# A change to a kernel

A Trainium2 kernel in raw Bass. Each change is traced through the code before it is run; then its result is given, and at the end why.

## The inputs

From the reference program:

~~~python
D_MODEL = 1024
BATCH = 1
SEQ = 256
DEPTH = 2
GRID_W = 64
CTX_LEN = 256
D_MIX = 1024
HEAD_DIM = 64
EPS = 1e-6
A_GROUPS = 4
A_WIDTH = A_GROUPS * HEAD_DIM
CHUNK = 128
B_HEADS = 8
B_KV_HEADS = 2
B_GROUP = B_HEADS // B_KV_HEADS
B_WIDTH = B_HEADS * HEAD_DIM
B_KV_WIDTH = B_KV_HEADS * HEAD_DIM
Q_BLOCK = 128
ATTN_SCALE = HEAD_DIM ** -0.5
ROPE_THETA = 10000.0
HALF_ROT = HEAD_DIM // 2
ROPE_FREQS = HALF_ROT // 2
C_HEADS = 4
C_WIDTH = C_HEADS * HEAD_DIM
M_CHUNK = 128
F_BIAS_LO = 3.0
F_BIAS_HI = 6.0
SPLIT_SIZES = (A_WIDTH, A_WIDTH, A_WIDTH,
               B_WIDTH, B_KV_WIDTH, B_KV_WIDTH, B_WIDTH,
               C_WIDTH, C_WIDTH, C_WIDTH, C_WIDTH, C_WIDTH, 4 * C_HEADS)
D_IN = 3 * A_WIDTH + 2 * B_WIDTH + 2 * B_KV_WIDTH + 5 * C_WIDTH + 4 * C_HEADS
N_MIXERS = 2
N_A_LAYERS = (DEPTH + 1) // 2
N_B_LAYERS = DEPTH // 2
ATTN_SCALE_2 = HEAD_DIM ** -0.5
A_DILATED = ((128, 1), (512, 4), (2048, 16))
A_N_GROUPS = 3
B_HEADS_2 = D_MODEL // HEAD_DIM
def setup_inputs(seed=0):
    out = dict(first_inputs(seed))
    for name, value in second_inputs(seed + 1).items():
        if name != "x":
            out[name + "_2"] = value
    return out
def setup_inputs(seed=0):
    import zlib
    import numpy as np
    out = dict(_drawn_inputs(seed))
    spreads = {}
    factors = {'b_ada': 4.506,
     'g_norm': 5.502,
     'b_s': 8.0,
     'g_q': 8.0,
     'g_k': 8.0,
     'g_head': 8.0,
     'norm_mix_2': 8.0,
     'norm_ffn_2': 4.813,
     'rel_bias_2': 4.696,
     'a_q_norm_2': 8.0,
     'a_k_norm_2': 8.0,
     'b_f_bias_2': 8.0,
     'b_q_norm_2': 8.0,
     'b_k_norm_2': 8.0,
     'router_group_b_2': 7.751,
     'router_expert_b_2': 8.0}
    for name, (base, spread) in spreads.items():
        noise = np.random.default_rng([zlib.crc32(name.encode()), seed]).standard_normal(out[name].shape)
        drawn = base * np.exp(spread * noise) if base else spread * noise
        out[name] = __import__('jax').numpy.asarray(drawn.astype(out[name].dtype))
    for name, factor in factors.items():
        out[name] = (out[name] * factor).astype(out[name].dtype)
    return out
~~~

## The kernel

This version passes the check below. Parts that the changes do not touch are left out, as marked.

~~~python
from contextlib import ExitStack
import numpy as np
import concourse.bass as bass
from concourse import mybir
F32 = mybir.dt.float32
F32R = mybir.dt.float32r
ALU = mybir.AluOpType
ACT = mybir.ActivationFunctionType
AX = mybir.AxisListType
D = 1024
KB = D // 128
T = 4
# ... lines 13 to 19 left out
D_IN = 3344
AU, AV, AZ, BQ, BK, BV, BZ, CQ, CK, CV, CO, CZ, CG = 0, 256, 512, 768, 1280, 1408, 1536, 2048, 2304, 2560, 2816, 3072, 3328
# ... lines 22 to 24 left out
N_EXP = 16
CONV = 3
# ... lines 27 to 30 left out
MOE_ITEMS = [(0, 0), (0, 1)] + [it for x in range(1, N_EXP) for it in ((x, 0), (x, 1), (x - 1, 2))] + [(N_EXP - 1, 2)]
# ... lines 32 to 46 left out
def max_steps(group):
    t0, blocks, _ = group
# ... lines 49 to 52 left out
        for half in range(2):
# ... lines 54 to 60 left out
        for kind, layer, c in MODS_BEHIND[0].get(n, ()):
# ... lines 62 to 68 left out
    for n, (lo, hi) in enumerate(CHUNKS):
        chunk("win", 1, lo, hi)
        for kind, layer, c in MODS_BEHIND[1].get(n, ()):
# ... lines 72 to 76 left out
    for half in range(2):
# ... lines 78 to 94 left out
def build(nc, A, out):
    es = ExitStack()
    with es:
        def sb(name, cols, rows=128):
# ... lines 99 to 104 left out
        XT = sb("XT", KB * 512).rearrange("p (k n) -> p k n", k=KB)
        p_at = nc.sbuf_base
        Pf = sb("P", T * D_IN)
        P = Pf.rearrange("p (t d) -> p t d", t=T)
# ... lines 109 to 122 left out
        GRf = sb("GR", 2 * D)
        GR = GRf.rearrange("p (s d) -> p s d", s=2)
# ... lines 125 to 145 left out
        Ef = sb("E", 2 * 768)
        E = Ef.rearrange("p (a n) -> p a n", a=2)
# ... lines 148 to 162 left out
        ps = es.enter_context(nc.psum_tensor("ps", [128, 4096], F32))[:, :]
        hankel = nc.dram_tensor("hankel", [2, 3, 48, HANKEL], F32).ap()
        def bank(b, lo=0, hi=512):
            return ps[:, b * 512 + lo:b * 512 + hi]
# ... lines 167 to 182 left out
        decay, wk, inter, expm = (args[:, 32 * n:32 * n + 32] for n in range(4))
        den = sm(8)
        gtmp = sm(64)
# ... lines 186 to 192 left out
        def S(name):
            if name not in sem:
                sem[name] = es.enter_context(nc.semaphore(name))
            return sem[name]
# ... lines 197 to 214 left out
            def up(self, name, k=1):
                self.n[name] = self.n.get(name, 0) + k
                return self.n[name]
            def at(self, name):
                return self.n.get(name, 0)
# ... lines 220 to 222 left out
        index = {}
# ... lines 224 to 248 left out
        for n, it in enumerate(flat):
            kind = it[0]
            if kind == "ada":
                ada_items += 1
                released.append(("ada_used", ada_items))
                continue
            if kind == "ada2":
                dve_items += 1
                released.append(("dve_freed", dve_items))
                continue
            first = len(it) < 5 or it[4] == 0
            if kind == "win":
                if first:
                    units += T if it[1] == 0 or CTX_LAST[CHUNKS.index(it[2:4])] else 2
                    if it[1] == 0:
                        released.append(("win_used", 7 * CHUNKS.index(it[2:4]) + 4))
                        continue
            elif kind in ("awin", "bwin"):
# ... lines 267 to 271 left out
                continue
            elif kind == "bwf":
                units += 2
            elif kind in ("wout", "awout", "bwout"):
# ... lines 276 to 280 left out
                released.append(("outp", outs + tiles - 1 if it[2] == 0 else outs))
                continue
            else:
                released.append(("w_lo", 48 * it[1] + MOE_ITEMS.index(it[2:4]) + 1))
                continue
            released.append(("proj", units))
        def used(n):
            r = released[n]
            return [(S(name), value) for name, value in (r if isinstance(r, list) else [r])]
        ADA_ORDER = [(0, ch) for ch in range(4)] + [it[1:] for n in range(7) for it in MODS_BEHIND[0].get(n, ())]
        def ada_index(l, ch):
            return ADA_ORDER.index((l, ch))
# ... lines 293 to 298 left out
        def unit_moe(i, x, t):
            return 20 * i + MOE_UNITS.index((x, t)) + 1
        def conv_used(i, m):
            x, part = MOE_ITEMS[m]
            if part == 1:
                return "moe_gu", unit_moe(i, x, PLACES[EXPERTS[x][0]][-1])
            return "w_used", 31 * i + sum(p != 1 for _, p in MOE_ITEMS[:m + 1])
        GI = Pf[:, 13092:13096].bitcast(mybir.dt.int32)
        PM = GR[:, 1, 512:1024].rearrange("p (n t j) -> p n t j", n=2, t=2)
        PMT = GR[:, 1, 0:512].rearrange("p (n t j) -> p n t j", n=2, t=2)
        YG = Pf[:, 4096:6144].rearrange("p (n d) -> p n d", n=2)
        block = es.enter_context(nc.Block())
        @block.sync
        def _(sp):
            def free(n):
                for s_, value in used(n):
                    sp.wait_ge(s_, value)
            def load(dst, src):
                sp.dma_start(dst, src).then_inc(S(rows_sem), 16)
# ... lines 318 to 340 left out
            while n < len(flat):
                if flat[n][0] != "moe":
# ... lines 343 to 350 left out
                    continue
# ... lines 352 to 403 left out
        def win_block(q):
# ... lines 405 to 407 left out
            cols = slice((k % 4) * w, (k % 4) * w + w)
# ... lines 409 to 412 left out
        ident_r, causal, both = rounded[:, 0:128], [rounded[:, 128:256], rounded[:, 256:384]], rounded[:, 384:400]
# ... lines 414 to 463 left out
        def act_block2(act, c, link, norm, transposed_rows, evict, from_dve, rstd_small, exponentials, row_sums, row_logs, gate_rows_out, s_):
# ... lines 465 to 469 left out
            def high_of(item_kind, chunks, first, n, k):
# ... lines 471 to 476 left out
                if q >= 4:
                    name, value = released_block(q - 4)
                    act.wait_ge(S(name), value)
# ... lines 480 to 485 left out
            def qkv(item_kind, chunks, first, gain, beside=None):
# ... lines 487 to 494 left out
                def out(kind, dst, t):
                    if kind == "v":
                        evict(dst[:, t, :], lambda b: b)
                    else:
                        u = c.up("evict") - 1
                        act.wait_ge(S("proj"), u + 1)
                        s_.activation(PTf[:, 512 * t:512 * t + 512], bank(u % 4), ACT.Copy)
                        s_.activation(Ef[:, 512 * t:512 * t + 512], bank(u % 4), ACT.Square).then_inc(S("evict"), 1)
# ... lines 503 to 538 left out
            def moe(i):
                norm(LAT, lambda s: A2[:, i, 1, :], lambda s: M2[:, i, 24:32])
                first = index[("moe", i, 0, 0)]
                def high(m):
# ... lines 543 to 545 left out
                    if m >= CONV:
                        name, value = conv_used(i, m - CONV)
                        act.wait_ge(S(name), value)
# ... lines 549 to 552 left out
                def sorted_tokens(half):
# ... lines 554 to 560 left out
                    s_.activation(XP[:, 0, ks], XT[:, ks, 0:256], ACT.Copy).then_inc(S("x_hi"), 1)
# ... lines 562 to 568 left out
                s_.activation(GR[:, 1, 0:512], bank(2), ACT.Copy).then_inc(S("perm_T_sb"), 1)
# ... lines 570 to 607 left out
        def dve_block2(dve, c, invert_rstd, link, to, tt, ts, from_act, from_pe, ada_ops, ada_cols, pending, mods, norm, row_max, split_max, columns_of, out_proj, v):
# ... lines 609 to 625 left out
            def qkv(item_kind, chunks, first, mod=None, beside={}):
# ... lines 627 to 631 left out
                for n in range(len(chunks) + 1):
                    if before in ("q", "k"):
                        for t in range(2):
                            dve.wait_ge(S("evict"), c.up("evict"))
# ... lines 636 to 673 left out
            def moe(i):
# ... lines 675 to 689 left out
                mx, sm_, gw, w, v1, v2, e1, place = (r2(1) for _ in range(8))
# ... lines 691 to 708 left out
                to("d2p", tt(hot, hot, bc(w, 4), ALU.is_equal))
# ... lines 710 to 734 left out
                to("d2p", tt(GR[:, 1, 512:1024].rearrange("p (m j) -> p m j", m=4), rows(bank(2, 0, 128), 4),
# ... lines 736 to 743 left out
                def sorted_tokens(half):
                    for k in range(4 * half + 1, 4 * half + 4, 2):
                        dve.wait_ge(S("px"), 8 * i + k + 1)
                        v.tensor_scalar(XT[:, k, 0:256], bank(k, 0, 256), A2[:, i, 1, k:k + 1], M2[:, i, 24 + k:25 + k],
                                        ALU.mult, ALU.add).then_inc(S("px_dve"), 1)
                    dve.wait_ge(S("x_hi"), 2 * i + half + 1)
                    ks = slice(4 * half, 4 * half + 4)
                    tt(XP[:, 1, ks], XT[:, ks, 0:256], XP[:, 0, ks].bitcast(F32), ALU.subtract).then_inc(S("x_lo"), 1)
# ... lines 752 to 755 left out
                link(v.reduce_sum(place, q, AX.X))
                link(tt(q, rows(W4, 2), bc(place, 4), ALU.is_equal))
# ... lines 758 to 764 left out
                link(tt(ig, hot1, hot2, ALU.add))
                g4 = g16.rearrange("p (t s e) -> p t s e", t=2, s=4)
                link(tt(g4[:, 0], bc(q[:, 0], 4), rows(ig[:, 0], 4), ALU.mult))
                to("d2p", tt(g4[:, 1], bc(q[:, 1], 4), rows(ig[:, 1], 4), ALU.mult))
                low(1)
# ... lines 770 to 775 stand in the diff
                        dve.wait_ge(S("moe_exp"), n)
                        h_, col = Ef[:, 256 * u:256 * u + 256], 16 * t + 4 * s + e
                        link(v.scalar_tensor_tensor(h_, h_, 1.0, bank(u, 0, 256), ALU.add, ALU.mult))
                        v.scalar_tensor_tensor(h_, h_, GT[:, col:col + 1], bank(u, 256, 512), ALU.mult, ALU.mult
                                               ).then_inc(S("moe_hid"), 1)
                    if x + 1 < N_EXP:
                        low(MOE_ITEMS.index((x + 1, 1)))
                    low(MOE_ITEMS.index((x, 2)))
                    for t, u, n in us:
                        dve.wait_ge(S("moe_hT"), n)
                        h_ = slice(256 * u, 256 * u + 256)
                        tt(HP[:, 1, h_], bank(u, 0, 256), HP[:, 0, h_].bitcast(F32), ALU.subtract
# ... lines 788 to 802 stand in the diff
                        x = X[:, 2 + t, 512 * n:512 * n + 512]
                        ins = tt(x, x, bank(2 * t + n), ALU.add)
                        if n == 0:
                            link(ins)
                    to("x_tile", ins)
# ... lines 808 to 815 left out
            def finals(p, b):
                dve.wait_ge(S("pv"), c.at("pv"))
                for i in range(2):
                    o, s = slice(64 * i, 64 * i + 64), slice(64 - 64 * i, 128 - 64 * i)
                    link(v.reciprocal(RINV2[o, :], b[s, 256 * i:256 * i + 256]))
                for i in range(2):
                    o = slice(64 * i, 64 * i + 64)
# ... lines 823 to 895 left out
            dve.wait_ge(S("evict"), c.up("evict", 2))
# ... lines 897 to 914 left out
        def pe_block2(pe, c, mm, tp, ada, norm_by_tile, unit, project, from_dve, head, max_rows_transposed, row_bank, gate_rows, out_proj, gate_sets):
# ... lines 916 to 920 left out
            def qkv(item_kind, chunks, first, x, mod=False, beside={}):
                before = None
                for n in range(len(chunks)):
                    us = [c.up("proj") - 1 for _ in range(2)]
                    pe.wait_ge(S("evict"), us[1] - 3)
                    for k in range(8):
# ... lines 927 to 931 left out
                        for t in range(2):
                            ins = passes(bank(us[t] % 4), lambda s: YP[:, s, k, 128 * t:128 * t + 128],
                                         lambda s: b[:, s], k == 0, k == 7)
                            if k == 7:
                                ins.then_inc(S("proj"), 1)
# ... lines 937 to 954 left out
                pe.wait_ge(S("evict"), c.at("proj"))
# ... lines 956 to 959 left out
            def moe(i):
# ... lines 961 to 983 left out
                for k in range(KB):
                    if k == 4:
                        pe.wait_ge(S("gate_rows_sb"), 3 + 2 * i + 2)
# ... lines 987 to 991 left out
                for n in range(2):
                    for t in range(2):
                        ins = tp(bank(2, 256 * n + 128 * t, 256 * n + 128 * t + 128), PM[:, n, t, :])
                ins.then_inc(S("perm_T"), 1)
                def sorted_gates():
                    from_dve()
# ... lines 998 to 1003 left out
                def ready(x, part):
                    m = MOE_ITEMS.index((x, part))
# ... lines 1006 to 1021 left out
                def transposes(x):
                    for t in PLACES[EXPERTS[x][0]]:
                        u = 2 * (x % 2) + t
                        pe.wait_ge(S("moe_hid"), unit_moe(i, x, t))
                        for f in range(2):
                            ins = tp(bank(u, 128 * f, 128 * f + 128), Ef[:, 256 * u + 128 * f:256 * u + 128 * f + 128])
                        ins.then_inc(S("moe_T"), 1)
                def down(x):
                    w = ready(x, 2).rearrange("p s (f n) -> p s f n", f=2)
                    first_, last = {0: 0, 1: 0}, {0: N_EXP - 3, 1: N_EXP - 1}
                    for t in PLACES[EXPERTS[x][0]]:
                        u = 2 * (x % 2) + t
                        pe.wait_ge(S("h_lo"), unit_moe(i, x, t))
                        for n in range(2):
# ... lines 1036 to 1040 left out
                            if x == N_EXP - 1:
                                ins.then_inc(S("moe_y"), 1)
                    if x < N_EXP - 1:
                        ins.then_inc(S("w_used"), 1)
                gate_up(0, 0)
                sorted_gates()
                gate_up(0, 1)
                for x in range(1, N_EXP):
                    gate_up(x, 0)
# ... lines 1050 to 1065 stand in the diff
                    for i in range(2):
                        mm(bank(b + i, lo, hi), q[head(i), idx, 128 * t:128 * t + 128], k[head(i), idx, 0:hi - lo],
                           start=(t == 0), stop=False)
                more(b).then_inc(S("row_scores"), 1)
            def transposed_scores(q, k, idx, u, p, more):
                for lo, hi, kb in ((0, 256, 0), (256, 384, 1)):
                    for i in range(2):
                        mm(bank(2 * (u % 2) + i, lo, hi), k[head(i), idx, 128 * kb:128 * kb + 128],
                           q[head(i), idx, 128 * kb:256], start=(kb == 0), stop=False)
# ... lines 1075 to 1078 left out
            def values(chain, heads, u, b, start, stop):
                for i, h in enumerate(heads):
                    for kb, (lo, hi) in enumerate(((0, 256), (256, 384))):
                        ins = mm(b[:, 256 * i + 128 * kb:256 * i + 256], values_and_ones(chain(kb), h, i),
                                 PB2[:, u % 2, i, lo:hi], start=(start and i == 0 and kb == 0),
                                 stop=(stop and i == 1 and kb == 1))
                ins.then_inc(S("pv"), 1)
            def dilated_attention(half):
# ... lines 1087 to 1107 left out
                def values_of(u):
# ... lines 1109 to 1112 left out
                    values(lambda kb: DV[:, kb, g], (2 * p, 2 * p + 1), u, bank(4 + p % 2), g == 0, g == 2)
# ... lines 1114 to 1224 left out
        def mlstm_units(l):
            return [(j, d) for j in range(4) for d in range(2) if j >= 2 or l == 0]
        def from_states(l, n):
            return 6 * l + sum(j > 0 for j, _ in mlstm_units(l)[:n + 1])
# ... lines 1229 to 1234 left out
        YB = [AU, AU + 128, BQ, BQ + 128, BQ + 256, BQ + 384, CO, CO + 128]
        @block.gpsimd
        def _(pool):
# ... lines 1238 to 1247 left out
            def high(q):
# ... lines 1249 to 1252 left out
                if q >= 4:
                    name, value = win_block_used(q - 4)
                    pool.wait_ge(S(name), value)
# ... lines 1256 to 1281 left out
        def _(act):
# ... lines 1283 to 1307 left out
            act.dma_start(Pf[0:33, 5000:5000 + 3 * HANKEL], A["bucket_onehot"]).then_inc(S("oh_in"), 16)
# ... lines 1309 to 1365 left out
            def first_layer_rows(scale, shift):
                def high(k):
                    act.wait_ge(S("xt_act" if k % 2 == 0 else "xt_dve"), k // 2 + 1)
                    s_.activation(XH[:, k], XT[:, k], ACT.Copy).then_inc(S("xt_hi"), 1)
# ... lines 1370 to 1381 left out
            def evict(dst, src):
                u = c.up("evict") - 1
                act.wait_ge(S("proj"), u + 1)
                s_.activation(dst, src(bank(u % 4)), ACT.Copy).then_inc(S("evict"), 1)
            def from_dve():
                act.wait_ge(S("d2a"), c.up("d2a"))
# ... lines 1388 to 1458 left out
            def block1(l):
# ... lines 1460 to 1480 left out
                act.wait_ge(S("evict"), c.at("evict"))
# ... lines 1482 to 1496 left out
            def gate_rows_out(n):
                for s in range(n):
                    act.wait_ge(S("gate_rows"), c.up("gate_rows"))
                    s_.activation(GR[:, s, :], ps[:, 2048 + 1024 * s:3072 + 1024 * s], ACT.Copy
                                  ).then_inc(S("gate_rows_sb"), 1)
# ... lines 1502 to 1506 left out
        def _(dve):
# ... lines 1508 to 1512 left out
            def to(name, ins):
                ins.then_inc(S(name), 1)
                dve.wait_ge(S(name), c.up(name))
            def tt(out_, a, b, op):
                return v.tensor_tensor(out_, a, b, op)
# ... lines 1518 to 1613 left out
            def first_layer_rows(scale, shift):
                def low(k):
                    dve.wait_ge(S("xt_hi"), k + 1)
                    tt(XL[:, k], XT[:, k], XH[:, k].bitcast(F32), ALU.subtract).then_inc(S("xt_lo"), 1)
# ... lines 1618 to 1744 left out
            def attention_block1(l, gate_exponents):
# ... lines 1746 to 1764 left out
                def finals(g):
                    t0, _, kv = groups[g]
                    dve.wait_ge(S("pv"), c.at("pv"))
                    to("o_used", v.tensor_copy(P[:, t0:t0 + 2, BQ + 256 * kv:BQ + 256 * kv + 256],
# ... lines 1769 to 1778 left out
                for g, (_, blocks, _) in enumerate(groups):
                    for kb in range(blocks):
# ... lines 1781 to 1789 left out
                        if kb == 0 and g > 0:
# ... lines 1791 to 1802 left out
                    columns_of("ada2", 0, ch, bank(6 + c.at("ada") % 2, 0, 8))
            def out_proj(tiles, side, behind=None):
                dve.wait_ge(S("gate_rows_sb"), c.up("gate_rows_sb", len(set(side(t) for t in tiles))))
                for t in tiles:
                    for n in range(2):
                        u = c.up("outp") - 1
                        dve.wait_ge(S("outp"), u + 1)
                        x = X[:, t, n * 512:n * 512 + 512]
                        to("outp_used", tt(Ef[:, 0:512], bank(u % 4), GR[:, side(t), n * 512:n * 512 + 512], ALU.mult))
                        ins = tt(x, x, Ef[:, 0:512], ALU.add)
                        if n == 0:
                            link(ins)
                    to("x_tile", ins)
                    (behind or (lambda t: invert_rstd([t])))(t)
            def twice_inverted(t):
                y = XS[:, t - 2, :]
# ... lines 1819 to 1828 left out
            def block1(l):
# ... lines 1830 to 1834 left out
                for k, (lo, hi) in enumerate(CHUNKS):
# ... lines 1836 to 1838 left out
                    if k == 6 and l == 1:
                        ada_cols()
                        to("d2p", v.memset(gtmp[:, 0:1], 0.0))
# ... lines 1842 to 1844 left out
                    dve.wait_ge(S("evict"), c.up("evict", units))
                    if before[1]:
                        ada_sums(3 + k, before[1])
                    if k == 6 and l == 0:
                        mods("ada", 1)
                        to("d2p", v.memset(gtmp[:, 0:1], 0.0))
# ... lines 1851 to 1860 left out
                to("d2p", tt(Z, LI, BB[:, 0:32], ALU.subtract))
                from_pe()
                to("d2p", v.tensor_copy(Ef[:, 0:512], bank(4)))
                n = len(L)
                from_pe()
                for g in range(4):
                    src = ps[:, 5 * 512 + g * 256:5 * 512 + g * 256 + 64 * n].rearrange("p (t d) -> p t d", t=n)
                    u = P[:, L[0]:L[0] + n, AU + 64 * g:AU + 64 * g + 64]
                    link(v.scalar_tensor_tensor(u, src, VA[:, VBS + 4 * l + g:VBS + 4 * l + g + 1], u,
                                                ALU.add, ALU.mult))
                y = P[:, L[0]:L[0] + n, AU:AV]
                link(tt(y, y, P[:, L[0]:L[0] + n, AZ:BQ], ALU.mult))
                from_pe()
                to("d2p", v.reduce_max(zmax, bank(7, 64, 192)[0:32, :], AX.X))
# ... lines 1875 to 1877 left out
                for q in range(8):
                    if q % 4 >= 2 or l == 0:
# ... lines 1880 to 1882 left out
                        to("d2p", tt(z4, src, rows(mask[q // 4], 4), ALU.add))
                        link(v.reduce_max(MX[:, 4 * q:4 * q + 4], z4, AX.X))
                def gate_exponents():
# ... lines 1886 to 1896 left out
                    link(tt(q3(inter), mj, q3(MT), ALU.subtract))
                    link(tt(expm, BB[:, 0:32], MT, ALU.add))
                    link(ts(NMT, MT, -1.0))
                    to("d2a", ts(expm, expm, -1.0))
                attention_block1(l, gate_exponents)
                if l == 1:
                    mods("ada2", 0)
# ... lines 1904 to 1910 stand in the diff
                to("d2a", v.memset(gtmp[:, 0:1], 0.0))
                from_pe()
                for k in range(4):
                    y = P[:, L[0]:L[0] + n, BQ + 128 * k:BQ + 128 * k + 128]
                    ins = tt(y, y, bank(k, 0, 128 * n).rearrange("p (t n) -> p t n", t=n), ALU.mult)
                    if k < 3:
                        link(ins)
                to("d2p", ins)
# ... lines 1919 to 1924 left out
                link(tt(x3, x3, P[:, L[0]:L[0] + n, CZ:CG], ALU.mult))
                y = P[:, L[0]:L[0] + n, CO:CZ]
                to("d2p", tt(y, y, x3, ALU.mult))
                out_proj(L, lambda t: 0 if t >= 2 else 1, twice_inverted if l == 1 else None)
                c.up("evict", 14)
            def by_half(n, width):
                return ps[:, 1024 * (n % 2):1024 * (n % 2) + 1024].rearrange("p (r c) -> p r c", r=2)[:, :, 0:2 * width] \
                    .rearrange("p r (a n) -> p r a n", a=2)
            def head_sums(l, tiles):
                x3 = P[:, 0 if l == 0 else 2:T, CQ:CK]
# ... lines 1935 to 1939 left out
            def states(l):
                d5 = decay.rearrange("p (d j a r) -> p r j d a", d=2, j=4, a=2)
                for r in range(2):
                    o = slice(64 * r, 64 * r + 64)
# ... lines 1944 to 1952 left out
            def mlstm(l):
                units = mlstm_units(l)
# ... lines 1955 to 1959 left out
                def scaled_state(n):
# ... lines 1961 to 1963 left out
                    dve.wait_ge(S("from_state"), from_states(l, n))
                    q = 4 * d + j
                    e = PTf[:, 260 * (n % 2):260 * (n % 2) + 260].rearrange("p (a r n) -> p r a n", a=2, r=2)
                    to("inter", tt(e, by_half(n, 65), bc(inter[:, 4 * q:4 * q + 4].rearrange("p (a r) -> p r a", a=2), 65),
# ... lines 1968 to 1974 left out
                    to("num_used", tt(e, e, num, ALU.add) if j else v.tensor_copy(e, num))
# ... lines 1976 to 2014 left out
        def _(pe):
            c = Count()
            mm = nc.tensor.matmul
            def tp(o, i):
                n = i.shape[0]
                return nc.tensor.transpose(o, i, ident[0:n, 0:n])
# ... lines 2021 to 2024 left out
            tp(bank(6, 128, 224), vrows[0:96, 256:384]).then_inc(S("vec_T"), 1)
# ... lines 2026 to 2035 left out
            def ada_rows(l, ch):
                a = ada_index(l, ch)
                for half in range(2):
                    n = index[("ada", l, 512 * ch, 512 * ch + 512, half)]
# ... lines 2040 to 2056 left out
            def norm(tiles, blocks=range(KB)):
                for k in blocks:
                    for t in tiles:
                        if k == 0:
                            pe.wait_ge(S("xs"), c.up("xs"))
                        ins = tp(bank(k, 128 * t, 128 * t + 128), XS[:, t, 128 * k:128 * k + 128])
                    ins.then_inc(S("xs_T"), 1)
                if k == KB - 1:
# ... lines 2065 to 2068 left out
            def norm_by_tile(tiles):
                complete = c.up("x_tile", len(tiles))
                def transposes(t, blocks):
                    for k in blocks:
                        ins = tp(bank(k, 128 * t, 128 * t + 128), XS[:, t, 128 * k:128 * k + 128])
                        if t == tiles[-1]:
                            ins.then_inc(S("xs_T"), 1)
                for t in tiles[:-1]:
                    pe.wait_ge(S("xs"), c.up("xs"))
                    transposes(t, range(4, KB))
# ... lines 2079 to 2082 left out
                transposes(tiles[-1], range(KB))
                pe.wait_ge(S("xt_act"), c.up("xt_act", 4))
                pe.wait_ge(S("xt_dve"), c.up("xt_dve", 4))
            def unit(fill):
                u = c.up("proj") - 1
                if u >= 4:
                    pe.wait_ge(S("evict"), u - 3)
                fill(bank(u % 4)).then_inc(S("proj"), 1)
            def project(b, t, its, lo, hi, width, kk=4, lhs=lambda kb, t: XT[:, kb, 128 * t:128 * t + 128]):
                for half, n in enumerate(its):
                    item_ready(pe, n)
                    w = slot(n)[:, 0:kk * width].rearrange("p (k n) -> p k n", k=kk)
                    for k in range(kk):
                        ins = mm(b[:, 0:hi - lo], lhs(half * kk + k, t), w[:, k, lo:hi],
                                 start=(half == 0 and k == 0), stop=(half == len(its) - 1 and k == kk - 1))
                return ins
            def project_split(n):
                w = CHUNKS[n][1] - CHUNKS[n][0]
                us = [c.up("proj") - 1 for _ in range(T)]
                for k in range(KB):
                    q = 8 * n + k
# ... lines 2104 to 2107 left out
                    for t in range(T):
                        if k == 0 and us[t] >= 4:
                            pe.wait_ge(S("evict"), us[t] - 3)
                        b, cols = bank(us[t] % 4, 0, w), slice(128 * t, 128 * t + 128)
                        mm(b, XH[:, k, cols], hi, start=(k == 0), stop=False)
                        mm(b, XH[:, k, cols], lo, start=False, stop=False)
                        ins = mm(b, XL[:, k, cols], hi, start=False, stop=(k == KB - 1))
                        if k == KB - 1:
                            ins.then_inc(S("proj"), 1)
                    if k < KB - 1:
                        ins.then_inc(S("win_used"), 1)
            def from_dve(n=1):
                pe.wait_ge(S("d2p"), c.up("d2p", n))
            def head(i):
                return slice(64 * i, 64 * i + 64)
            def max_rows_transposed(at):
                pe.wait_ge(S("max_rows"), c.up("max_rows"))
                tp(bank(at, 0, 128), NH.rearrange("p i n -> p (i n)")).then_inc(S("max_T"), 1)
# ... lines 2126 to 2135 left out
            def attention_block1(l):
                groups, chunks = GROUPS[l], MODS_DURING[l]
                units = [(g, kb) for g, (_, blocks, _) in enumerate(groups) for kb in range(blocks)]
                steps = row_steps(l)
                def step(n):
                    g, t, a = steps[n]
                    t0, blocks, kv = groups[g]
                    b = row_bank(n, 8, True)
                    for t in (0, 1) if t is None else (t,):
                        for i in range(2):
                            o = bank(b + i) if blocks == 4 else bank(b + i, 256 * t, 256 * t + 256)
                            ins = mm(o, QT[head(i), 2 * kv + a, 128 * (t0 + t):128 * (t0 + t) + 128],
                                     KT[head(i), kv, 0:128 * blocks], start=True, stop=True)
                    ins.then_inc(S("row_scores"), 1)
                def transposed_scores(u):
                    g, kb = units[u]
                    t0, _, kv = groups[g]
                    for i in range(2):
                        mm(bank(2 * (u % 2) + i), KT[head(i), kv, 128 * kb:128 * kb + 128],
# ... lines 2155 to 2159 left out
                def values(u):
                    g, kb = units[u]
                    _, blocks, kv = groups[g]
                    pe.wait_ge(S("probs"), probs0 + u + 1)
                    if kb == 0 and g > 0:
                        pe.wait_ge(S("o_used"), c.up("o_used"))
                    for i in range(2):
                        ins = mm(bank(4)[head(i), :], P[:, kb, BV + 64 * kv:BV + 64 * kv + 64], PB[u % 2][:, 512 * i:512 * i + 512],
                                 start=(kb == 0), stop=(kb == blocks - 1))
# ... lines 2169 to 2174 left out
                for u, (g, kb) in enumerate(units):
                    if kb == 0:
# ... lines 2177 to 2190 left out
                for _ in chunks[1 if len(steps) > 8 else 0:]:
                    ada(1)
            def gate_rows(cols):
                for s, col in enumerate(cols):
                    for k in range(KB):
                        ins = mm(ps[:, 2048 + 1024 * s + 128 * k:2048 + 1024 * s + 128 * k + 128],
                                 col[:, k:k + 1].to_broadcast([128, 128]), ident, start=True, stop=True)
                    ins.then_inc(S("gate_rows"), 1)
            def out_proj(kind, l, tiles, lhs):
                pe.wait_ge(S("evict"), c.at("proj"))
                for t in tiles:
                    for n in range(2):
                        its = [index[(kind, l, n * 512, n * 512 + 512, h)] for h in range(2)]
                        u = c.up("outp") - 1
                        if u - outp0[0] >= 4:
                            pe.wait_ge(S("outp_used"), u - 3)
                        project(bank(u % 4), t, its, 0, 512, 512, lhs=lhs).then_inc(S("outp"), 1)
                outp0[0] = c.at("outp")
            outp0, gate_sets = [0], [0]
            def mlstm(l):
                units, done = mlstm_units(l), 8 * l
                def tile_and_rows(n):
                    j, d = units[n]
                    t = tile_of(j, d)
                    return slice(128 * t, 128 * t + 128), t, 4 * d + j, d, j
                def queries_by_keys(n):
                    cols, _, _, _, _ = tile_and_rows(n)
                    if n >= 2 and units[n - 2][0] > 0:
                        pe.wait_ge(S("inter"), from_states(l, n - 2))
                    for h in range(4):
                        at = 64 * (h - h % 2)
                        ins = mm(bank(2 * (n % 2) + h % 2, at, at + 128), MQT[head(h % 2), h // 2, cols],
                                 MKT[head(h % 2), h // 2, cols], start=True, stop=True)
                    ins.then_inc(S("qk"), 1)
                def transposed(n):
                    cols, _, q, d, j = tile_and_rows(n)
# ... lines 2227 to 2229 left out
                    for h in range(4):
                        ins = tp(bank(4 + n % 2, 128 * h, 128 * h + 128), ZM[:, q, 128 * h:128 * h + 128])
# ... lines 2232 to 2234 left out
                    for h in range(4):
                        at = 65 * (h // 2)
                        ins = mm(bank(2 * (n % 2) + h % 2, at, at + 65), MQT[head(h % 2), h // 2, cols],
                                 STATES[j][head(h % 2), d, h // 2, :], start=True, stop=True)
                    ins.then_inc(S("from_state"), 1)
                def numerators(n):
                    _, t, _, _, _ = tile_and_rows(n)
                    pe.wait_ge(S("z_T_sb"), done + n + 1)
                    if n >= 2:
                        pe.wait_ge(S("num_used"), done + n - 1)
# ... lines 2245 to 2249 left out
                for j in range(3):
                    for d in range(2):
                        for h in range(4):
                            ins = mm(products_of_keys(j)[head(h % 2), d, h // 2, :],
                                     P[:, tile_of(j, d), CK + 64 * h:CK + 64 * h + 64], VWS[j][:, d, h, :],
# ... lines 2255 to 2263 left out
            def block1(l):
# ... lines 2265 to 2267 left out
                if l == 0:
                    norm(range(T), range(6, KB))
                else:
                    norm_by_tile(range(T))
                for k, (lo, hi) in enumerate(CHUNKS):
                    its = [index[("win", l, lo, hi, h)] for h in range(2)]
                    if l == 0:
                        project_split(k)
                    for t in range(T) if l == 1 else ():
                        r = (lo, hi) if (l == 0 or t >= 2) else CTX_LAST[k]
                        if r:
                            unit(lambda b: project(b, t, its, r[0] - lo, r[1] - lo, hi - lo))
# ... lines 2280 to 2288 left out
                from_dve()
# ... lines 2290 to 2292 left out
                for a in range(4):
                    unit(lambda b: [tp(b[:, 128 * t:128 * t + 128], P[:, t, BQ + 128 * a:BQ + 128 * a + 128]) for t in L][-1])
                for a in range(2):
                    unit(lambda b: [tp(b[:, 128 * t:128 * t + 128],
                                       KD[:, t, a, :]) for t in range(T)][-1])
                for col in (CQ, CK):
                    for a in range(2):
                        unit(lambda b: [tp(b[:, 128 * t:128 * t + 128], P[:, t, col + 128 * a:col + 128 * a + 128]) for t in L][-1])
                for g in range(4):
                    ins = tp(bank(4, 128 * g, 128 * g + 128), WS[:, l, g, :])
                ins.then_inc(S("p2d"), 1)
                from_dve(2)
                for g in range(4):
                    ins = mm(ps[:, 5 * 512 + 256 * g:5 * 512 + 256 * g + 64 * n].rearrange("p (t d) -> p t d", t=n),
                             Ef[:, 128 * g:128 * g + 128], P[:, L[0]:L[0] + n, AV + 64 * g:AV + 64 * g + 64],
                             start=True, stop=True)
                ins.then_inc(S("p2d"), 1)
                tp(bank(7, 64, 192)[0:32, :], Z).then_inc(S("p2d"), 1)
                from_dve()
                mm(bank(5, 0, 32), zmax.to_broadcast([32, 128]), ident[0:32, 0:32], start=True, stop=True
                   ).then_inc(S("p2d"), 1)
                for n_, q in enumerate(q for q in range(8) if q % 4 >= 2 or l == 0):
                    if n_ >= 2:
                        from_dve()
# ... lines 2317 to 2319 left out
                    ins.then_inc(S("p2d"), 1)
                from_dve(2)
                pe.wait_ge(S("evict"), c.at("proj"))
                attention_block1(l)
# ... lines 2324 to 2330 stand in the diff
                ins.then_inc(S("p2d"), 1)
                gate_rows([M1[:, l, s, 16:24] for s in range(gate_sets[0])])
                for kb in (0, 1, 6, 7):
                    if kb in (0, 6):
                        from_dve()
                    unit(lambda b: [tp(b[:, 128 * t:128 * t + 128], P[:, t, YB[kb]:YB[kb] + 128]) for t in L][-1])
                out_proj("wout", l, L, lambda kb, t: P[:, t, BQ + 128 * (kb - 2):BQ + 128 * (kb - 1)] if 2 <= kb < 6
                         else XT[:, kb, 128 * t:128 * t + 128])
            pe.wait_ge(S("silu_done"), 1)
            ada_rows(0, 0)
            ada_rows(0, 1)
            pe.wait_ge(S("oh_in"), 16)
            pe.wait_ge(S("rel_in"), 16)
            pe.wait_ge(S("chain_pool"), 1)
            for g in range(3):
                mm(bank(g, 0, HANKEL)[0:48, :], RELB[0:33, :], Pf[0:33, 5000 + g * HANKEL:5000 + (g + 1) * HANKEL],
# ... lines 2347 to 2357 left out
            pe_block2(pe, c, mm, tp, ada, norm_by_tile, unit, project, from_dve, head, max_rows_transposed, row_bank, gate_rows, out_proj, gate_sets)
# ... lines 2359 to 2371 left out
        for half, at in ((0, s // 64), (1, s % 64)):
# ... lines 2373 to 2416 left out
~~~

## The check

Each version is built for the chip and then run in the instruction-level simulator with its race detector on. The run must end, and the outputs must be finite and agree with the reference within bounds. A version can fail by a data race, a semaphore race, a deadlock, NaN or inf, wrong values, a read of memory that it has not written, or a refusal by the build. The simulator fills memory that was never written with NaN and refuses most reads of bytes that still belong to an earlier tile.

## Change 1, to the kernel above

~~~diff
--- before.py
+++ after.py
@@ -770,6 +770,9 @@
                 from_pe()
                 link(ts(GT, bank(7, 0, 32), 0.5))
                 low(2)
+                def gated(place, n):
+                    cols = slice(512 * n, 512 * n + 512)
+                    tt(YG[:, place, cols], bank(4 + 2 * place + n), GR[:, 0, cols], ALU.mult).then_inc(S("yg"), 1)
                 for x, (s, e) in enumerate(EXPERTS):
                     us = [(t, 2 * (x % 2) + t, unit_moe(i, x, t)) for t in PLACES[s]]
                     for t, u, n in us:
@@ -788,15 +791,15 @@
                            ).then_inc(S("h_lo"), 1)
                     if x + 2 < N_EXP:
                         low(MOE_ITEMS.index((x + 2, 0)))
-                dve.wait_ge(S("gate_rows_sb"), c.up("gate_rows_sb"))
-                name, value = conv_used(i, MOE_ITEMS.index((N_EXP - 3, 2)))
-                dve.wait_ge(S(name), value)
-                for t in range(2):
-                    for n in range(2):
-                        if t == 1:
-                            dve.wait_ge(S("moe_y"), 2 * i + n + 1)
-                        cols = slice(512 * n, 512 * n + 512)
-                        tt(YG[:, t, cols], bank(4 + 2 * t + n), GR[:, 0, cols], ALU.mult).then_inc(S("yg"), 1)
+                    if x == N_EXP - 2:
+                        dve.wait_ge(S("gate_rows_sb"), c.up("gate_rows_sb"))
+                        name, value = conv_used(i, MOE_ITEMS.index((N_EXP - 3, 2)))
+                        dve.wait_ge(S(name), value)
+                        for n in range(2):
+                            gated(0, n)
+                for n in range(2):
+                    dve.wait_ge(S("moe_y"), 2 * i + n + 1)
+                    gated(1, n)
                 for t in range(2):
                     for n in range(2):
                         dve.wait_ge(S("y_rows"), 4 * i + 2 * t + n + 1)
@@ -1050,16 +1053,20 @@
                     transposes(x - 1)
                     gate_up(x, 1)
                     down(x - 1)
+                def token_rows(place, t, n):
+                    pe.wait_ge(S("yg"), 4 * i + 2 * place + n + 1)
+                    ins = mm(bank(2 * t + n), PMT[:, place, t, :], YG[:, place, 512 * n:512 * n + 512],
+                             start=(place == 0), stop=(place == 1))
+                    if place == 1:
+                        ins.then_inc(S("y_rows"), 1)
                 transposes(N_EXP - 1)
+                for t, n in ((0, 0), (0, 1), (1, 0)):
+                    token_rows(0, t, n)
                 down(N_EXP - 1)
-                for nt in range(2):
-                    for t in range(2):
-                        for n in range(2):
-                            pe.wait_ge(S("yg"), 4 * i + 2 * nt + n + 1)
-                            ins = mm(bank(2 * t + n), PMT[:, nt, t, :], YG[:, nt, 512 * n:512 * n + 512],
-                                     start=(nt == 0), stop=(nt == 1))
-                            if nt == 1:
-                                ins.then_inc(S("y_rows"), 1)
+                token_rows(0, 1, 1)
+                for t in range(2):
+                    for n in range(2):
+                        token_rows(1, t, n)
             def row_scores(q, k, idx, n, ahead, more, sums=False):
                 b = row_bank(n, ahead, sums)
                 for lo, hi, t in ((0, 128, 0), (128, 384, 1)):
@@ -1904,7 +1911,6 @@
                 dve.wait_ge(S("zm_exp"), 32 + 16 * l)
                 dve.wait_ge(S("bz_silu"), 2 * l + 2)
                 mlstm(l)
-                to("d2p", v.memset(gtmp[:, 0:1], 0.0))
                 n = len(L)
                 x3 = P[:, L[0]:L[0] + n, CQ:CK]
                 head_sums(l, range(n - 2, n))
@@ -2324,7 +2330,7 @@
                 mlstm(l)
                 gate_sets[0] = 2 if l == 0 else 1
                 pe.wait_ge(S("bz_silu"), 2 * l + 2)
-                from_dve()
+                pe.wait_ge(S("inter"), from_states(l, len(mlstm_units(l)) - 1))
                 for k in range(4):
                     for t in L:
                         ins = tp(bank(k, 128 * (t - L[0]), 128 * (t - L[0]) + 128), P[:, t, BZ + 128 * k:BZ + 128 * k + 128])
~~~

### Trace

1. Hunks in order.
 - DVE `moe`: adds `gated(place, n)`, which reads bank `4 + 2*place + n` and `GR[:, 0]`, writes `YG`, and increments `yg`.
 - DVE `moe`: place 0 moves to the end of trip x == 14, with the `gate_rows_sb` and `conv_used` waits. Place 1 stays after the loop behind `moe_y`.
 - PE `moe`: adds `token_rows`. Three place-0 products (banks 0, 1, 2) go before `down(15)`, and bank 3 plus all of place 1 go after it.
 - DVE `block1`: removes `to("d2p", v.memset(...))` after `mlstm(l)`.
 - PE `block1`: `from_dve()` becomes `pe.wait_ge(S("inter"), from_states(l, last))`, ahead of transposes into banks 0..3.

2. Is the place-0 sum finished when DVE reads banks 4 and 5? `last = {0: N_EXP - 3, 1: N_EXP - 1}` makes expert 13 the last for place 0. The item index of (x, 2) is 3x + 4 for x below 15, so (13, 2) is item 43. `conv_used` gives `w_used` >= 31i plus the non-1 parts among items 0..43. PE issues gate_up(14,0), transposes(13), gate_up(14,1), down(13), which matches items 41, 42, 43. The increment sits on the last matmul of `down(13)`. The sum is complete.

3. Can that earlier wait block for ever? `down(13)` needs `h_lo` of expert 13, set in DVE trip 13, and gate_up(14,1) needs weights lowered in trip 13 or before. Neither needs anything DVE does after the wait. `gate_rows_sb` for i = 0 is the fifth (3 from block1, one from out_proj, one here), and PE already waits for `3 + 2 * i + 2` within the sort, at k == 4. No cycle.

4. Counts of `yg`: DVE increments in order (0,0), (0,1), (1,0), (1,1), giving 4i+1 .. 4i+4. PE waits for `4 * i + 2 * place + n + 1`: 1, 2, 1, then 2, then 3, 4, 3, 4. `y_rows` rises in the order (t,n) = (0,0), (0,1), (1,0), (1,1), as DVE expects. `moe_y` is 2i+1 and 2i+2 from `down(15)`, which does not stand behind anything DVE does after `moe_y`. All values are reachable.

5. PSUM of the early products. Expert 14 is place 1 only, so u = 0 + 1 = bank 1. Its last DVE read, `tt(HP[:, 1, h_], bank(u, 0, 256), ...)`, precedes `gated(0, 0)` in trip 14, and `yg` carries that order to PE. Expert 15 uses u = 3, and bank 3 is written by `token_rows` only after `down(15)`, which waited for `h_lo` of expert 15. Banks 0 and 2 belong to earlier experts. `down(15)` accumulates in banks 6 and 7, so no start flag in banks 0..2 touches them. The Trainium skill's PSUM page limits what `first_mm` clears to the output's bank, and these groups use separate banks.

6. `YG` is `Pf[:, 4096:6144]`, now first written while `gate_up(15, ...)` and `down(14)` may still run. Formerly DVE had passed `moe_hT` of expert 15, hence `transposes(15)` and `down(14)` were done. Do the converted weights or `XP` share these bytes? The definitions of both are left out, so this stays open and carries no verdict.

7. The block1 handshake: counts first. PE and DVE each lose one `d2p`, so later pairs stay aligned. `from_states(0, 7)` = 6, as units with j = 1, 2, 3 in two directions number 6. `from_states(1, 3)` = 6 + 4 = 10. DVE increments `inter` once per such unit, so both values are reached.

8. What did the removed `from_dve()` order? DVE issued the memset after all of `mlstm(l)`, including `to("num_used", tt(e, e, num, ALU.add) if j else ...)` of the last unit. `to` also makes DVE wait for that increment, so `d2p` meant every DVE read of mLSTM PSUM had finished. The new wait ends at `to("inter", tt(e, by_half(n, 65), ...))` of the last unit, which covers its reads of banks 0..3 through `by_half`.

9. For unit n = 7 of l = 0, DVE does `inter` first: it writes `e`, and the `num_used` instruction then reads `e` together with `num`. So `inter` = 6 says nothing about the read of `num`. Does PE wait for it elsewhere? `numerators(n)` has `if n >= 2: pe.wait_ge(S("num_used"), done + n - 1)`. At n = 7 that is 6, so units 6 and 7 are not covered. The printed lines after `mlstm(l)` hold only the `bz_silu` and `inter` waits.

10. Does PE then overwrite the numerator's bank? `from_state` products use banks 0..3 and the `ZM` transposes fill bank `4 + n % 2`. The exact numerator bank is left out, but the work that follows covers all of PSUM at l = 0. The `BZ` transposes write banks 0..3. With `gate_sets[0] = 2`, `gate_rows` writes `ps[:, 2048 + 1024 * s + 128 * k ...]`, which is banks 4, 5 for s = 0 and 6, 7 for s = 1. Its printed body has no wait.

11. Can another wait close it? `p2d` flows from PE to DVE. The `from_dve()` in the `for kb in (0, 1, 6, 7)` loop comes after `gate_rows`. `bz_silu` comes from GpSimd, and no printed line ties it to the last numerator read. In time, PE finishes the last numerator matmuls, finds `inter` already met and runs 16 transposes and 16 small matmuls while DVE's read of `num` need only be pending. The Trainium skill's overview says engines run in parallel unless a semaphore stands between them, and its PSUM page adds that TensorE and VectorE in one bank and quadrant collide even on different columns. A closing `num_used` wait in the unprinted tail of PE's `mlstm` would be an escape. The old handshake made one unnecessary.

12. Weighing: the MoE reordering closes on counts and banks, with the home of `YG` unseen. In block1, met first, the replaced wait covers `inter` but not the last `num_used`, so the gate-row matmuls or the transposes overwrite PSUM that DVE still has to read. A race detector should report this on any schedule. Forecast: a data race in PSUM after the first layer's mLSTM.

Verdict before the run: it fails with a data race (chance of passing: 23 in 100).

### Result

The version failed with a data race.

~~~text
PsumBankConflict: PSUM bank conflict (core 0): PE WRITE(ps) and the earlier DVE READ(ps) both use PSUM bank 6, partitions 0-31, and nothing orders them: the earlier instruction is DVE instruction #311 and engine PE is only synchronized with DVE instructions through #310.
Prior Instruction I-4135 : DVE TensorTensor wait:S[num]>=7 out=[dt.float32@PT_set:[[1536, 128], [1, 260]]] in=[dt.float32@PT_set:[[1536, 128], [1, 260]], dt.float32@ps_set+3072:[[4096, 128], [1, 260]]] op=AluOpType.add  update:S[num_used]++1
Current Instruction I-8400 :  PE Matmult out=[dt.float32@ps_set+3072:[[4096, 128], [1, 128]]] in=[dt.float32@K_set:[[1230, 128], [1, 128]], dt.float32@M1_set+40:[[96, 128], [0, 128]]] start_tensor_calc=True stop_tensor_calc=True tile_size=(128, 128) tile_position=(0, 0) 
~~~

## Why change 1 failed

Another version passed the same check. Against the failing version (the hunks that bear on the fault; 5 others are left out):

~~~diff
--- before.py
+++ after.py
@@ -2335,13 +2345,15 @@
                     for t in L:
                         ins = tp(bank(k, 128 * (t - L[0]), 128 * (t - L[0]) + 128), P[:, t, BZ + 128 * k:BZ + 128 * k + 128])
                 ins.then_inc(S("p2d"), 1)
+                pe.wait_ge(S("num_used"), 8 * l + len(mlstm_units(l)))
                 gate_rows([M1[:, l, s, 16:24] for s in range(gate_sets[0])])
-                for kb in (0, 1, 6, 7):
-                    if kb in (0, 6):
-                        from_dve()
-                    unit(lambda b: [tp(b[:, 128 * t:128 * t + 128], P[:, t, YB[kb]:YB[kb] + 128]) for t in L][-1])
+                def y_blocks(kbs):
+                    from_dve()
+                    for kb in kbs:
+                        unit(lambda b: [tp(b[:, 128 * t:128 * t + 128], P[:, t, YB[kb]:YB[kb] + 128]) for t in L][-1])
+                y_blocks((0, 1))
                 out_proj("wout", l, L, lambda kb, t: P[:, t, BQ + 128 * (kb - 2):BQ + 128 * (kb - 1)] if 2 <= kb < 6
-                         else XT[:, kb, 128 * t:128 * t + 128])
+                         else XT[:, kb, 128 * t:128 * t + 128], lambda: y_blocks((6, 7)))
             pe.wait_ge(S("silu_done"), 1)
             ada_rows(0, 0)
             ada_rows(0, 1)
~~~

The change replaced PE's `from_dve()` after `mlstm(l)`, which answered a DVE memset issued after every mLSTM read, with `pe.wait_ge(S("inter"), from_states(l, ...))`. At l = 0 that waits for `inter` 6, the scaling of the last unit. It does not cover the later numerator reads. `numerators(7)` waits only for `num_used` 0 + 7 - 1 = 6, so units 6 and 7 stay unordered.

I-4135 waits for `num` 7, so it is likely unit 6's `to("num_used", tt(e, e, num, ALU.add) ...)`. It reads `ps_set+3072`, bank 6. PE is synchronized only through DVE #310, one short of it; #310 is likely the last `inter`. I-8400 is the first `gate_rows` matmul for s = 1: 2048 + 1024 = 3072, and `M1_set+40` is 24 + 16.

The repair's `pe.wait_ge(S("num_used"), 8 * l + len(mlstm_units(l)))` before `gate_rows` waits for 8, then 12, which covers every numerator read. It cures the race. The `inter` wait can stay, because the `BZ` transposes before it write only banks 0..3.

The rule is in the message and in the Trainium skill's PSUM page: a TensorE write and a VectorE read in one bank and quadrant need ordering. If the two overlap in time, the hardware raises `PSUM_COLLISION` and the read may return wrong data, and a matmul that lands first destroys the numerators (not run).

The trace in hindsight. Steps 9 and 10 decided it: `num_used` is awaited only to 6, and s = 1 writes banks 6 and 7. The numerator bank, left open in step 10, is 6 for the reported read, likely unit 6's; step 9 dwelt on unit 7 but named both. The result closes step 11's two escapes: neither `bz_silu` nor an unprinted `num_used` wait orders the pair. Step 12's "or the transposes" was only a hedge; the report names a gate-row matmul. Step 11's 16 transposes rest on the left-out `L`; 8 gate-row matmuls precede the reported one. Step 6's doubt about `YG` in `Pf` is not settled, as the report falls in block1.

To carry over. When a general handshake between two engines is replaced by a wait on one specific semaphore, list every PSUM read the old one covered, the last units of a software pipeline included, and compare their banks with each write that follows up to the next wait that covers those reads.
